# A change to a kernel

A Trainium2 kernel in raw Bass. Each change is traced through the code before it is run; then its result is given, and at the end why.

## The inputs

From the reference program:

~~~python
D_MODEL = 1024
BATCH = 1
SEQ = 2048
DEPTH = 1
D_MIX = D_MODEL
A_WIDTH = D_MIX // 2
A_GROUPS = 4
A_CH = A_WIDTH // A_GROUPS
CHUNK = 128
SB_WIDTH = D_MIX - A_WIDTH
SB_HEADS = 8
SB_HEAD_DIM = SB_WIDTH // SB_HEADS
QBLK = 128
IN_WIDTH = 2 * A_WIDTH + 3 * SB_WIDTH
MEM_LEN = 256
X_HEADS = 4
X_HEAD_DIM = D_MODEL // X_HEADS
N_GROUPS = 4
EXPERTS_PER_GROUP = 8
N_EXPERTS = N_GROUPS * EXPERTS_PER_GROUP
TOP_K = 2
D_EXPERT = D_MODEL // 2
MOE_BLOCK = 128
EPS = 1e-6
kernel_name = "hybrid_gmlp_stickbreak_hiermoe_trunk"
_drawn_inputs = setup_inputs
def setup_inputs(seed: int = 0) -> dict:
    key = jax.random.key(seed)
    ks = jax.random.split(key, 32)
    f32 = jnp.float32
    n = lambda k, shape, s: jax.random.normal(k, shape, f32) * s
    gain = lambda k, shape: 1.0 + 0.05 * jax.random.normal(k, shape, f32)
    L, D = DEPTH, D_MODEL
    return {
        "x": jax.random.normal(ks[0], (BATCH, SEQ, D), f32),
        "mem": jax.random.normal(ks[1], (BATCH, MEM_LEN, D), f32),
        "norm_mix": gain(ks[2], (L, D)),
        "w_in": n(ks[3], (L, D, IN_WIDTH), D ** -0.5),
        "v_norm": gain(ks[4], (L, A_GROUPS, A_CH)),
        "w_spatial": n(ks[5], (L, A_GROUPS, CHUNK, CHUNK), CHUNK ** -0.5),
        "b_spatial": gain(ks[6], (L, A_GROUPS, CHUNK)),
        "out_norm_a": gain(ks[7], (L, A_WIDTH)),
        "out_norm_b": gain(ks[8], (L, SB_WIDTH)),
        "w_out": n(ks[9], (L, D_MIX, D), D_MIX ** -0.5),
        "norm_cross": gain(ks[10], (L, D)),
        "norm_mem": gain(ks[11], (L, D)),
        "w_xq": n(ks[12], (L, D, D), D ** -0.5),
        "w_xk": n(ks[13], (L, D, D), D ** -0.5),
        "w_xv": n(ks[14], (L, D, D), D ** -0.5),
        "w_xo": n(ks[15], (L, D, D), D ** -0.5),
        "norm_moe": gain(ks[16], (L, D)),
        "w_group": n(ks[17], (L, D, N_GROUPS), D ** -0.5),
        "b_group": n(ks[18], (L, N_GROUPS), 0.01),
        "w_router": n(ks[19], (L, D, N_EXPERTS), D ** -0.5),
        "b_router": n(ks[20], (L, N_EXPERTS), 0.01),
        "w1": n(ks[21], (L, N_EXPERTS, D, D_EXPERT), D ** -0.5),
        "w3": n(ks[22], (L, N_EXPERTS, D, D_EXPERT), D ** -0.5),
        "w2": n(ks[23], (L, N_EXPERTS, D_EXPERT, D), D_EXPERT ** -0.5),
        "norm_final": gain(ks[24], (D,)),
    }
def setup_inputs(seed=0):
    import zlib
    import numpy as np
    out = dict(_drawn_inputs(seed))
    spreads = {}
    factors = {'norm_cross': 5.245,
     'norm_mem': 4.79,
     'b_group': 33.108,
     'b_router': 33.081,
     'norm_moe': 5.006}
    for name, (base, spread) in spreads.items():
        noise = np.random.default_rng([zlib.crc32(name.encode()), seed]).standard_normal(out[name].shape)
        drawn = base * np.exp(spread * noise) if base else spread * noise
        out[name] = __import__('jax').numpy.asarray(drawn.astype(out[name].dtype))
    for name, factor in factors.items():
        out[name] = (out[name] * factor).astype(out[name].dtype)
    return out
~~~

## The kernel

This version passes the check below. Parts that the changes do not touch are left out, as marked.

~~~python
import numpy as np
import concourse.bass as bass
from concourse import mybir
from concourse.alu_op_type import AluOpType as ALU
from contextlib import ExitStack
ACT = mybir.ActivationFunctionType
AX = mybir.AxisListType
F32 = mybir.dt.float32
F32R = mybir.dt.float32r
BF16 = mybir.dt.bfloat16
I32 = mybir.dt.int32
U32 = mybir.dt.uint32
U8 = mybir.dt.uint8
P = 128
BANK = 512
LINE, LINE_AT = 512, 192
EPS = 1e-6
class Scope:
    def __init__(self, nc, stack, stage):
        self.nc, self.stack, self.stage, self.sems = nc, stack, stage, []
        stack.callback(self.close)
# ... lines 22 to 29 left out
    def sbuf(self, name, shape, dtype=F32):
        if dtype == F32R:
            self.line_up()
        return self.stack.enter_context(self.nc.sbuf_tensor(f"{self.stage}_{name}", shape, dtype))
    def two_views(self, name, shape):
        self.line_up()
        at = self.next_at()
        cut = self.sbuf(name, shape, F32R)
        return cut, self.over(f"{name}_raw", shape, F32, at)
    def next_at(self):
        return -(-self.nc.sbuf_base // 32) * 32
    def over(self, name, shape, dtype, at):
        return self.nc.alloc_sbuf_tensor_at(f"{self.stage}_{name}", shape, dtype, offset=at)
    def psum(self, name, shape, dtype=F32):
        return self.stack.enter_context(self.nc.psum_tensor(f"{self.stage}_{name}", shape, dtype))
    def sem(self, name):
        self.sems.append(self.nc.alloc_semaphore(f"{self.stage}_{name}"))
        return self.sems[-1]
# ... lines 48 to 54 left out
    for _ in range(count):
        pe.matmul(out, ident, ident, start=True, stop=True)
def wait_past(engine, sem, count):
    if not isinstance(count, int) or count > 0:
        engine.wait_ge(sem, count)
def project(nc, x, gain, w_in, v_gain, w_spatial, b_spatial, out_gain, ident, half, ident_bf, above, first_heads, qt, kt, v, ya, parked):
    tokens, width = x.shape
    tiles, rows = tokens // P, width // P
    groups, chan = v_gain.shape
# ... lines 64 to 66 left out
    U, G, Q, K, V = range(5)
# ... lines 68 to 87 left out
    Z_SLOTS, X_SLOTS, OUT_SLOTS = 4, 3, 3
    with ExitStack() as stack:
        s = Scope(nc, stack, "proj")
        at = first_heads.at
# ... lines 92 to 98 left out
        at = s.next_at()
        xs = s.sbuf("xs", [P, X_SLOTS, width])
# ... lines 101 to 105 left out
        at = s.next_at()
        gains = s.sbuf("gains", [P, width])
# ... lines 108 to 113 left out
        gated = s.sbuf("gated", [P, BANK])
        junk = s.sbuf("junk", [P, 2, width], BF16)
        stat = s.sbuf("stat", [P, tiles, 4])
# ... lines 117 to 123 left out
        x_loaded = [s.sem(f"x_loaded{i}") for i in range(X_SLOTS)]
# ... lines 125 to 127 left out
        filled, masked, gains_loaded, w_hi_done, w_lo_done = (
            s.sem(n) for n in ("filled", "masked", "gains_loaded", "w_hi_done", "w_lo_done"))
        squared, meaned, rooted, h_done, ht_done, hh_done, hl_done = (
            s.sem(n) for n in ("squared", "meaned", "rooted", "h_done", "ht_done", "hh_done", "hl_done"))
# ... lines 132 to 136 left out
        mixed, gate_done, y_squared, y_meaned, y_rooted, y_done = (
            s.sem(n) for n in ("mixed", "gate_done", "y_squared", "y_meaned", "y_rooted", "y_done"))
# ... lines 139 to 149 left out
                def load_x(t):
                    sp.dma_start(xs[:, t % X_SLOTS], x[t * P:(t + 1) * P, :]).then_inc(x_loaded[t % X_SLOTS], 16)
# ... lines 152 to 155 left out
                def store(n):
                    c, quad, f = units[n]
                    if c == V:
                        t, done = per * quad + f, values_before[n]
                        sp.wait_ge(v_copied, done + 1)
                        sp.dma_start(v[t * P:(t + 1) * P, :], v_out[:, done % 2]).then_inc(v_stored[done % 2], 16)
                    else:
                        done = heads_before[n]
                        sp.wait_ge(qk_lo, done + 1)
                        sp.dma_start((qt if c == Q else kt)[f, :, :, quad_cut(quad)].rearrange("a p t -> p a t"),
                                     as_f32(qk_out[:, done % OUT_SLOTS])).then_inc(qk_stored[done % OUT_SLOTS], 16)
# ... lines 167 to 170 left out
                def fetch(quad):
                    for part, h in enumerate((h_hi, h_lo)):
                        sp.dma_start(as_f32(h[:, quad % 2].rearrange("p r t -> p (r t)")), parked[quad, part]).then_inc(parked_in[quad % 2], 16)
# ... lines 174 to 258 left out
                def square(t):
                    act.wait_ge(x_loaded[t % X_SLOTS], 16 * (t // X_SLOTS + 1))
                    wait_past(act, squared, t - 1)
                    nc.scalar.activation(junk[:, t % 2], xs[:, t % X_SLOTS], ACT.Square, accum_out=stat[:, t, 0:1]).then_inc(squared, 1)
# ... lines 263 to 498 left out
        self.head_dim, self.tokens, self.per, self.chunks = head_dim, tokens, BANK // P, tokens // BANK
        s.line_up()
        self.at = s.next_at()
# ... lines 502 to 532 left out
def attend_stick(nc, qt, kt, v, loads, out_loads, ident, ident_bf, above, yb_t):
    pairs, head_dim, tokens = qt.shape[0], qt.shape[2] // 2, qt.shape[3]
    tiles = tokens // P
# ... lines 536 to 549 left out
    SLOTS, W_SLOTS, T_SLOTS, LEFTS = 4, 8, 6, 4
# ... lines 551 to 573 left out
            def _(pool):
                nc.gpsimd.memset(left[:, :, P::P], 1.0).then_inc(left_set, 1)
                nc.gpsimd.memset(any_row[:], 1.0).then_inc(left_set, 1)
                pool.wait_ge(left_set, 2)
                for n, (_, i, c, side, keys, _, _) in enumerate(units):
                    pool.wait_ge(take_done, n + 1)
                    pool.wait_ge(scanned, n + 1)
                    taken = weight[:, n % W_SLOTS, 0:keys]
                    after = left[:, (2 * i + side) % LEFTS, c * BANK + 1:c * BANK + keys + 1]
                    nc.gpsimd.tensor_tensor(taken, taken, after, ALU.mult).then_inc(weight_done, 1)
# ... lines 584 to 716 left out
    slots, width = loads.slots, loads.width
    tiles, rows, early = slots // P, width // P, loads.EARLY
# ... lines 719 to 748 left out
            def _(sp):
                sp.dma_start(wk_rest[:], w_k[early * P:, :].rearrange("(r p) c -> p r c", p=P)).then_inc(rest_loaded, 16)
                for i in range(2):
                    cut = slice(i * rows // 2, (i + 1) * rows // 2)
                    sp.dma_start(wv[:, cut], w_v.rearrange("(r p) c -> p r c", p=P)[:, cut]).then_inc(wv_loaded[i], 16)
                ahead.load_first(sp)
                for i in range(OutLoads.SLOTS):
                    sp.wait_ge(loads.x1_stored[i], 16 * len(range(i, out_tiles, OutLoads.SLOTS)))
            @block.gpsimd
            def _(pool):
                consts.build(nc, pool)
# ... lines 760 to 830 left out
    def __init__(self, s, ya, yb_gain, w_out, x):
        self.ya, self.gain, self.w_out, self.x = ya, yb_gain, w_out, x
        self.rows, self.width = w_out.shape[0] // P, w_out.shape[1]
        self.w_lo, self.w_raw = s.two_views("out_w", [P, self.rows, self.width])
        self.gains = s.sbuf("out_gains", [P, BANK // P])
        self.ys = s.sbuf("out_ys", [P, self.SLOTS, BANK])
        self.xs_at = s.next_at()
        self.xs = s.sbuf("out_xs", [P, self.SLOTS, self.width])
        self.w_loaded = [s.sem(f"out_w_loaded{r}") for r in range(self.rows)]
        self.gains_loaded = s.sem("out_gains_loaded")
        self.y_loaded, self.x_loaded = ([s.sem(f"out_{n}_loaded{i}") for i in range(self.SLOTS)] for n in "yx")
    def load_y(self, sp, t):
        sp.dma_start(self.ys[:, t % self.SLOTS], self.ya[t * P:(t + 1) * P, :]).then_inc(self.y_loaded[t % self.SLOTS], 16)
    def load_x(self, sp, t):
        sp.dma_start(self.xs[:, t % self.SLOTS], self.x[t * P:(t + 1) * P, :]).then_inc(self.x_loaded[t % self.SLOTS], 16)
# ... lines 846 to 857 left out
        self.mem, self.gain, self.w_k = mem, gain, w_k
        self.slots, self.width = mem.shape
        self.tiles, self.rows = self.slots // P, self.width // P
        size = 4 * self.width
        self.at = nc.sbuf_top // 32 * 32 - (self.tiles + 1 + self.EARLY) * size
        self.ms = s.over("mem_ms", [P, self.tiles, self.width], F32, self.at)
        self.gains = s.over("mem_gains", [P, self.width], F32, self.at + self.tiles * size)
        self.wk = s.over("mem_wk", [P, self.EARLY, self.width], F32, self.at + (self.tiles + 1) * size)
        self.stat = s.sbuf("mem_stat", [P, self.tiles, 4])
        self.loaded, self.wk_loaded = s.sem("mem_loaded"), s.sem("mem_wk_loaded")
        self.x1_stored = [s.sem(f"x1_stored{i}") for i in range(OutLoads.SLOTS)]
        self.squared, self.meaned, self.rooted, self.normed = (s.sem(f"mem_{n}") for n in ("squared", "meaned", "rooted", "normed"))
# ... lines 870 to 873 left out
    def square(self, nc, act, junk):
        act.wait_ge(self.loaded, 32)
        for n in range(self.tiles):
            nc.scalar.activation(junk[:, n], self.ms[:, n], ACT.Square, accum_out=self.stat[:, n, 0:1]).then_inc(self.squared, 1)
    def root(self, nc, pool, half):
        pool.wait_ge(self.meaned, 1)
        nc.gpsimd.tensor_tensor(self.stat[:, :, 2], self.stat[:, :, 1], half[:, 0:self.tiles], ALU.pow).then_inc(self.rooted, 1)
    def mean(self, nc, dve):
        dve.wait_ge(self.squared, self.tiles)
        nc.vector.tensor_scalar(self.stat[:, :, 1], self.stat[:, :, 0], 1.0 / self.width, EPS, ALU.mult, ALU.add).then_inc(self.meaned, 1)
# ... lines 884 to 888 left out
def project_out(nc, loads, yb_t, memory, ident, half, x1):
    tokens, width = x1.shape
    tiles, rows, pairs = tokens // P, width // P, yb_t.shape[1]
# ... lines 892 to 894 left out
    with ExitStack() as stack:
# ... lines 896 to 902 left out
        stat = s.sbuf("stat", [P, tiles, 2])
        junk = s.sbuf("junk", [P, memory.tiles, width], BF16)
# ... lines 905 to 908 left out
        w_lo, w_raw, ys, xs = loads.w_lo, loads.w_raw, loads.ys, loads.xs
        ones_set, w_hi_done, w_lo_done = s.sem("ones_set"), s.sem("w_hi_done"), s.sem("w_lo_done")
        b_hi, b_lo, a_hi, a_lo, t_done = (s.sem(n) for n in ("b_hi", "b_lo", "a_hi", "a_lo", "t_done"))
        squared, summed, totalled, meaned, rooted = (s.sem(n) for n in ("squared", "summed", "totalled", "meaned", "rooted"))
        z_done, added = s.sem("z_done"), s.sem("added")
        stored = memory.x1_stored
# ... lines 915 to 919 left out
        with nc.Block() as block:
# ... lines 921 to 934 left out
            def _(pool):
                nc.gpsimd.memset(ones[:], 1.0).then_inc(ones_set, 1)
                for t in range(tiles):
                    pool.wait_ge(meaned, t + 1)
                    nc.gpsimd.tensor_tensor(stat[:, t, 1:2], stat[:, t, 0:1], half[:, 0:1], ALU.pow).then_inc(rooted, 1)
                    if t == MEMORY_AT:
                        memory.root(nc, pool, half)
            @block.scalar
            def _(act):
# ... lines 944 to 952 left out
                def cut_w(these):
                    for r, bank in these:
                        act.wait_ge(loads.w_loaded[r], 16)
                        if r >= rows - pairs:
                            act.wait_ge(loads.gains_loaded, 16)
                            cut = nc.scalar.activation(w_hi[:, r, banks[bank]], w_raw[:, r, banks[bank]], ACT.Copy,
                                                       scale=loads.gains[:, r - rows + pairs:r - rows + pairs + 1])
# ... lines 960 to 976 left out
            def _(dve):
# ... lines 978 to 1000 left out
                def add(t, bank, part):
# ... lines 1002 to 1078 left out
class CrossLoads:
    def __init__(self, s, w_q, w_o):
        self.w_q, self.w_o = w_q, w_o
        self.xs = s.sbuf("cross_xs", [P, 2, w_q.shape[1]])
        self.work = s.sbuf("cross_work", [P, 4, w_q.shape[1]])
        self.wq_loaded = [s.sem(f"wq_loaded{i}") for i in range(2)]
        self.wo_loaded = [s.sem(f"wo_loaded{i}") for i in range(2)]
    def load_wq(self, sp, n):
        sp.dma_start(self.xs[:, n % 2], self.w_q[n * P:(n + 1) * P, :]).then_inc(self.wq_loaded[n % 2], 16)
# ... lines 1088 to 1090 left out
    def load_first(self, sp):
        for n in range(2):
            self.load_wq(sp, n)
# ... lines 1094 to 1100 stand in the diff
    heads = width // slots
    per_head = rows // heads
    n_group, n_logit = w_group.shape[1], logits.shape[2]
    scale = (width // heads) ** -0.5
    with ExitStack() as stack:
# ... lines 1106 to 1108 left out
        at = s.next_at()
# ... lines 1110 to 1118 left out
        xs, work = ahead.xs, ahead.work
        p_sb, x2_sb, hm_sb = work[:, 0], work[:, 1], work[:, 2]
        hm_t = work[:, 3].rearrange("p (r t) -> p r t", t=P)
        p_hi, p_lo = p_parts[:, 0], p_parts[:, 1]
        junk = s.sbuf("junk", [P, width], BF16)
# ... lines 1124 to 1129 stand in the diff
        x_ps = s.psum("x_ps", [P, width])
        wq_loaded, wo_loaded = ahead.wq_loaded, ahead.wo_loaded
        x_loaded = [s.sem(f"x_loaded{i}") for i in range(2)]
        names = ("consts_loaded gains_loaded wt_done wt_act wt_dve sk_done sk_cut sk_ready vo_done vo_cut vo_ready "
                 "res_loaded x2_stored hm_stored squared meaned rooted h_done ht_done hh_done hl_done scored maxed negated exped "
# ... lines 1135 to 1154 left out
        def there(b, lag):
            return not isinstance(b, int) or 0 <= b + lag < tiles
        with nc.Block() as block:
            @block.sync
            def _(sp):
                def load_x(t, slot):
                    sp.dma_start(xs[:, slot], x1[bass.ds(t * P, P), :]).then_inc(x_loaded[slot], 16)
# ... lines 1162 to 1175 left out
                sp.dma_start(b_logit[:, 0:n_group], b_group.partition_broadcast(P)).then_inc(consts_loaded, 16)
                sp.dma_start(b_logit[:, n_group:], b_router.partition_broadcast(P)).then_inc(consts_loaded, 16)
                sp.dma_start(w_logit[:, :, 0:n_group], w_group.rearrange("(r p) c -> p r c", p=P)).then_inc(consts_loaded, 16)
# ... lines 1179 to 1185 stand in the diff
                        sp.wait_ge(hm_done, b)
                        sp.dma_start(hm[bass.ds((b - 1) * P, P), :], hm_sb).then_inc(hm_stored, 16)
                        if there(b, 0):
                            sp.wait_ge(x2_stored, 16 * b)
                            load_residual(b)
                    if there(b, 2) and there(b, 4):
                        sp.wait_ge(ht_done, b + 3)
                        load_x(b + 4, slot)
# ... lines 1194 to 1204 stand in the diff
                        pool.wait_ge(m_meaned, b)
                        nc.gpsimd.tensor_tensor(m_stat[:, 2:3], m_stat[:, 1:2], half[:, 0:1], ALU.pow).then_inc(m_rooted, 1)
                    if there(b, 3):
                        root(b + 3)
                rounds(pool, step)
            @block.scalar
            def _(act):
# ... lines 1212 to 1216 left out
                def square(t, slot, nth):
                    act.wait_ge(x_loaded[slot], 16 * nth)
                    wait_past(act, h_done, t)
                    wait_past(act, m_squared, t - 3)
                    nc.scalar.activation(junk[:], xs[:, slot], ACT.Square, accum_out=stat[:, 0:1]).then_inc(squared, 1)
# ... lines 1222 to 1276 left out
            def _(dve):
# ... lines 1278 to 1291 left out
                count = [0]
# ... lines 1293 to 1453 left out
        tiles, experts = logits.shape[1], logits.shape[2] - n_group
        self.logits, self.consts, self.n_group, self.experts, self.most = logits, consts, n_group, experts, most
        self.at = at
        def place(name, shape, dtype=F32):
# ... lines 1458 to 1472 left out
        self.end = at
    def choose(self, nc, link, first, count):
        n_group, experts = self.n_group, self.experts
# ... lines 1476 to 1506 left out
    def __init__(self, s, tiles, experts, blocks):
        self.tiles, self.blocks = tiles, blocks
        self.far = 2 * tiles * P
        self.index = s.sbuf("index", [P, experts])
        self.lanes = s.sbuf("lanes", [P, P])
        self.lane = s.sbuf("lane", [P, 1])
        self.token = s.sbuf("token", [P, tiles])
        self.block_no = s.sbuf("block_no", [P, blocks])
        self.ones = s.sbuf("ones", [P, P], BF16)
        self.before = s.sbuf("before", [P, P], BF16)
        self.built = s.sem("built")
# ... lines 1518 to 1531 left out
        self.w1, self.w3, self.w2, self.hm = w1, w3, w2, hm
        self.width, self.hidden = w1.shape[1], w1.shape[2]
        self.rows, self.h_rows = self.width // P, self.hidden // P
        self.chunk = 2 * self.hidden
        self.set_size, self.w2_size = self.rows * self.chunk, self.h_rows * self.width
        s.line_up()
        self.at = s.next_at()
# ... lines 1539 to 1541 left out
        self.lo_at = s.next_at()
# ... lines 1543 to 1549 left out
        self.xg_cleared, self.listed, self.list_seen, self.gathered = (s.sem(n) for n in ("xg_cleared", "listed", "list_seen", "gathered"))
# ... lines 1551 to 1555 left out
        w, at = (self.w1, i) if i < self.rows // 2 else (self.w3, i - self.rows // 2)
# ... lines 1557 to 1575 left out
        nc.gpsimd.indirect_dma_start(out=self.xg[:], out_offset=None, in_=self.hm,
                                     in_offset=bass.IndirectOffsetOnAxis(ap=self.now[:].bitcast(U32), axis=0),
                                     bounds_check=self.hm.shape[0] - 1, oob_is_err=False).then_inc(self.gathered, 16)
def route(nc, logits, n_group, consts, picks, store, ident, slot_rows, slot_gates, block_end, block_expert, block_kind):
    tiles, n_logit = logits.shape[1], logits.shape[2]
    experts = n_logit - n_group
    blocks = slot_rows.shape[1]
    DEPTH, CHUNK = 2, 8
    with ExitStack() as stack:
# ... lines 1585 to 1616 left out
        marked, weighed, gated, slotted = s.sem("marked"), s.sem("weighed"), s.sem("gated"), s.sem("slotted")
# ... lines 1618 to 1621 left out
        with nc.Block(no_gpsimd_drain=True) as block:
            @block.sync
            def _(sp):
                for i in range(store.rows):
                    store.load_w13(sp, 0, i)
                for i in range(store.rows):
                    sp.wait_ge(store.w13_loaded[i], 16)
                    store.load_w13(sp, 1, i)
                for i in range(store.h_rows):
                    store.load_w2(sp, 0, i)
            @block.vector
            def _(dve):
                count = [0]
# ... lines 1635 to 1665 left out
                link(nc.vector.tensor_copy(dest_part[:, 0], dest_row[:]), "rows")
# ... lines 1667 to 1682 left out
                link(nc.vector.tensor_scalar(slot_rows[:], slot_ps[:, 0], float(consts.far), None, ALU.add), "slot_rows")
# ... lines 1684 to 1693 left out
            def _(pool):
                nc.gpsimd.memset(store.xg[:], 0.0).then_inc(store.xg_cleared, 1)
                pool.wait_ge(stepped, marks["slot_rows"])
                pool.wait_ge(store.xg_cleared, 1)
                store.gather(nc, pool, 0, slot_rows, None)
            @block.scalar
            def _(act):
# ... lines 1701 to 1707 left out
                for n in range(pairs):
# ... lines 1709 to 1713 left out
                    nc.scalar.activation(in_block[:, c % DEPTH, at, 1], equal[:, c % DEPTH, at], ACT.Copy,
                                         scale=gates[:, k, first + at:first + at + 1]).then_inc(gated, 1)
            @block.tensor
            def _(pe):
# ... lines 1718 to 1729 left out
                nc.tensor.matmul(row_ps[:], expert_col[:], ident, start=True, stop=True).then_inc(rowed, 1)
                keep_busy(nc.tensor, slot_ps[:].rearrange("p k b -> p (k b)")[:, 0:P], ident, 20)
                for n in range(pairs):
                    c, at = n // CHUNK, n % CHUNK
                    pe.wait_ge(marked, 2 * c + 2)
                    pe.wait_ge(weighed, c + 1)
# ... lines 1736 to 1757 stand in the diff
    set_size, chunk, w2_size = store.set_size, store.chunk, store.w2_size
    w13_hi, w13_lo, w2_hi, w2_lo, w2_raw, xg = store.w13_hi, store.w13_lo, store.w2_hi, store.w2_lo, store.w2_raw, store.xg
    w13_loaded, w2_loaded, w13_ready, gathered = store.w13_loaded, store.w2_loaded, store.w13_ready, store.gathered
    w2_at = store.w2_at
    LEAD = 1
    with ExitStack() as stack:
# ... lines 1764 to 1769 left out
        y_sb = s.sbuf("y", [P, width])
# ... lines 1771 to 1773 left out
        h_ps = s.psum("h_ps", [P, h_rows, P])
# ... lines 1775 to 1783 stand in the diff
            used = blocks_in_use(engine)
            step(0, True, True)
# ... lines 1786 to 1792 stand in the diff
                kind = engine.value_load(block_kind[0:1, bass.ds(b, 1)], min_val=0, max_val=2)
                with engine.If(kind == 0):
                    step(b, False, True, None, False, False)
                with engine.Else():
                    with engine.If(kind == 1):
                        e = engine.value_load(block_expert[0:1, bass.ds(b, 1)], min_val=0, max_val=experts - 1)
                        step(b, False, True, e, True, True)
# ... lines 1800 to 1805 stand in the diff
            def _(sp):
                def blocks_before(e):
                    return sp.value_load(block_end[0:1, bass.ds(e - 1, 1)], min_val=1, max_val=n_blocks)
                def next_w13(e):
                    sp.wait_ge(up_done, blocks_before(e - 1))
                    sp.sem_inc(w13_free, 1)
# ... lines 1812 to 1814 left out
                def next_w2(e, first):
                    if not first:
                        sp.wait_ge(y_done, blocks_before(e - 1))
                        sp.sem_inc(w2_free, 1)
# ... lines 1819 to 1823 left out
                with sp.Fori(3, experts) as e:
# ... lines 1825 to 1846 stand in the diff
                                                 bounds_check=tokens - 1, oob_is_err=False).then_inc(stored, 16)
                used = blocks_in_use(pool)
# ... lines 1849 to 1861 stand in the diff
                act.sem_inc(y_scaled, LEAD)
# ... lines 1863 to 1865 left out
                def high_x(b):
                    act.wait_ge(xt_done, b + 1)
                    if not isinstance(b, int) or b:
                        act.wait_ge(up_done, b)
# ... lines 1870 to 1874 left out
                def step(b, first, more, e, with_w13, with_w2):
# ... lines 1876 to 1890 left out
                    if not first:
                        act.wait_ge(y_done, b)
                        act.wait_ge(y_free, b)
# ... lines 1894 to 1896 left out
                        last.then_inc(y_scaled, 1)
                    if more:
                        act.wait_ge(ht_done, b + 1)
                        nc.scalar.copy(h_hi[:], h_ps[:]).then_inc(hh_done, 1)
                    if with_w2:
# ... lines 1902 to 1908 stand in the diff
                    for i in these:
# ... lines 1910 to 1918 left out
                def step(b, first, more, e, with_w13, with_w2):
                    if with_w13:
                        cut_w13(e + 1, range(0, 6))
                    if more:
# ... lines 1923 to 1926 left out
                        nc.vector.tensor_tensor(h_sb[:], u_ps[:], g_sb[:], ALU.mult).then_inc(gated, 1)
# ... lines 1928 to 1930 left out
                    if more:
                        dve.wait_ge(hh_done, b + 1)
                        nc.vector.tensor_tensor(h_lo[:], h_ps[:], as_f32(h_hi[:]), ALU.subtract).then_inc(hl_done, 1)
                    if with_w2:
                        for i in range(h_rows):
# ... lines 1936 to 1941 stand in the diff
                    pe.wait_ge(gathered, 16 * (b + 1))
                    if not isinstance(b, int) or b:
# ... lines 1944 to 1953 left out
                def step(b, first, more):
# ... lines 1955 to 1972 left out
                    if not first:
                        before = expert_of(b - 1)
# ... lines 1975 to 1984 left out
                        last.then_inc(y_done, 1)
                    if more:
                        pe.wait_ge(gated, b + 1)
                        for r in range(h_rows):
                            last = nc.tensor.transpose(h_ps[:, r], h_sb[:, r * P:(r + 1) * P], ident)
# ... lines 1990 to 2047 stand in the diff
    tiles, rows, slots = tokens // P, width // P, mem.shape[1]
    half_width, head_dim = width // 2, 64
    heads = half_width // head_dim
    n_group, experts, top_k = w_group.shape[2], w1.shape[1], 2
    n_blocks = (tokens * top_k - experts) // P + experts
    qt = nc.dram_tensor("qt_scratch", [heads // 2, 2, 2 * head_dim, tokens], F32).ap()
    kt = nc.dram_tensor("kt_scratch", [heads // 2, 2, 2 * head_dim, tokens], F32).ap()
    parked = nc.dram_tensor("parked_scratch", [2, 2, P, rows * BANK], F32).ap()
    v = nc.dram_tensor("v_scratch", [tokens, half_width], F32).ap()
    ya = nc.dram_tensor("ya_scratch", [tokens, half_width], F32).ap()
# ... lines 2058 to 2063 stand in the diff
        slot_rows = s.sbuf("slot_rows", [P, n_blocks + 3], I32)
        slot_gates = s.sbuf("slot_gates", [P, n_blocks + 3])
# ... lines 2066 to 2072 stand in the diff
            consts = RouteConstants(b, tiles, experts, n_blocks + 3)
            memory = MemLoads(b, nc, mem[0], norm_mem[0], w_xk[0])
            with ExitStack() as mixing:
                m = Scope(nc, mixing, "mix")
# ... lines 2077 to 2084 left out
                project_out(nc, out_loads, yb_t, memory, ident[:], half, x1)
            with ExitStack() as crossing:
                c = Scope(nc, crossing, "kv")
                key_t, value_t = c.sbuf("key_t", [P, rows, slots]), c.sbuf("value_t", [P, rows, slots])
# ... lines 2089 to 2100 stand in the diff
def kernel(**inputs):
    import concourse.bacc as bacc
# ... lines 2103 to 2113 left out
~~~

## The check

Each version is built for the chip and then run in the instruction-level simulator with its race detector on. The run must end, and the outputs must be finite and agree with the reference within bounds. A version can fail by a data race, a semaphore race, a deadlock, NaN or inf, wrong values, a read of memory that it has not written, or a refusal by the build. The simulator fills memory that was never written with NaN and refuses most reads of bytes that still belong to an earlier tile.

## Change 1, to the kernel above

~~~diff
--- before.py
+++ after.py
@@ -1094,7 +1094,7 @@
         for n in (0, 2):
             self.load_wo(sp, n)
 def attend_memory(nc, x1, gain_q, ahead, key_t, value_t, gain_moe, w_group, w_router, b_group, b_router,
-                  ident, half, x2, hm, logits, consts):
+                  ident, half, x2, hm, late, logits, consts):
     tokens, width = x1.shape
     tiles, rows = tokens // P, width // P
     slots = key_t.shape[2]
@@ -1124,6 +1124,8 @@
         stat = s.sbuf("stat", [P, 4])
         m_stat = s.sbuf("m_stat", [P, 4])
         soft_stat = s.sbuf("soft_stat", [P, 4, heads])
+        zeros = s.sbuf("zeros", [P, width // 2])
+        zeros_set, zeros_stored = s.sem("zeros_set"), s.sem("zeros_stored")
         h_ps = s.psum("h_ps", [P, rows, P])
         s_ps = s.psum("s_ps", [P, rows, P])
         z_ps = s.psum("z_ps", [P, width])
@@ -1179,7 +1181,11 @@
                 sp.dma_start(w_logit[:, :, n_group:], w_router.rearrange("(r p) c -> p r c", p=P)).then_inc(consts_loaded, 16)
                 sp.wait_ge(vo_done, rows)
                 load_residual(0)
+                sp.wait_ge(zeros_set, 1)
                 def step(b, slot):
+                    if there(b, 0):
+                        for part in range(2):
+                            sp.dma_start(late[bass.ds(b * P, P), part * width // 2:(part + 1) * width // 2], zeros[:]).then_inc(zeros_stored, 16)
                     if there(b, -1):
                         sp.wait_ge(added, b)
                         sp.dma_start(x2[bass.ds((b - 1) * P, P), :], x2_sb).then_inc(x2_stored, 16)
@@ -1194,11 +1200,13 @@
                 rounds(sp, step)
                 sp.wait_ge(x2_stored, 16 * tiles)
                 sp.wait_ge(hm_stored, 16 * tiles)
+                sp.wait_ge(zeros_stored, 32 * tiles)
             @block.gpsimd
             def _(pool):
                 def root(t):
                     pool.wait_ge(meaned, t + 1)
                     nc.gpsimd.tensor_tensor(stat[:, 2:3], stat[:, 1:2], half[:, 0:1], ALU.pow).then_inc(rooted, 1)
+                nc.gpsimd.memset(zeros[:], 0.0).then_inc(zeros_set, 1)
                 root(0)
                 def step(b, slot):
                     if there(b, -1):
@@ -1736,22 +1744,92 @@
                     pe.wait_ge(gated, n + 1)
                     nc.tensor.matmul(slot_ps[:].rearrange("p k b -> p (k b)"), in_slot[:, c % DEPTH, at],
                                      in_block[:, c % DEPTH, at].rearrange("p k b -> p (k b)"), start=n == 0, stop=n == pairs - 1).then_inc(slotted, 1)
-class FinishLoads:
-    GROUP = 4
-    def __init__(self, s, x2, gain):
-        self.s, self.x2, self.gain = s, x2, gain
+class Finish:
+    GROUP, LATE = 4, 2
+    def __init__(self, s, store, x2, late, gain, out):
+        self.x2, self.late, self.gain, self.out = x2, late, gain, out
         self.tiles, self.width = x2.shape[0] // P, x2.shape[1]
-        self.gains_loaded = s.sem("end_gains_loaded")
-        self.x_loaded = [s.sem(f"end_x_loaded{i}") for i in range(self.GROUP)]
-    def over_weights(self, store):
-        self.xs = self.s.over("end_xs", [P, self.tiles, self.width], F32, store.at)
-        self.gains = self.s.over("end_gains", [P, self.width], F32, store.lo_at)
-        self.end = store.lo_at + 4 * self.width
-    def load_gains(self, sp):
+        assert store.w1.shape[0] % 2 == 0
+        row, room = 4 * self.width, 4 * store.set_size
+        in_hi = room // row
+        in_lo = in_hi - self.LATE - 3
+        self.room = in_hi + in_lo
+        at = store.lo_at + in_lo * row
+        self.hi = s.over("end_hi", [P, in_hi, self.width], F32, store.at)
+        self.lo = s.over("end_lo", [P, in_lo, self.width], F32, store.lo_at)
+        self.gains = s.over("end_gains", [P, self.width], F32, at)
+        self.again = s.over("end_again", [P, self.LATE + 1, self.width], F32, at + row)
+        self.junk = s.over("end_junk", [P, self.width], BF16, at + (2 + self.LATE) * row)
+        self.count = self.tiles + self.LATE
+        self.stat = s.over("end_stat", [P, 3, self.count], F32, at + (2 + self.LATE) * row + row // 2)
+        self.rows = s.over("end_rows", [P, self.LATE], I32, at + (2 + self.LATE) * row + row // 2 + 12 * -(-self.count // 8) * 8)
+        self.loaded = [s.sem(f"end_loaded{i}") for i in range(self.room)]
+        self.stored = [s.sem(f"end_stored{i}") for i in range(self.room)]
+        (self.gains_loaded, self.squared, self.meaned, self.rooted, self.done, self.rows_listed, self.rows_seen, self.landed, self.late_stored, self.taken, self.summed) = (
+            s.sem(f"end_{n}") for n in ("gains_loaded", "squared", "meaned", "rooted", "done", "rows_listed", "rows_seen", "landed", "late_stored", "taken", "summed"))
+        self.put = [s.sem(f"end_put{i}") for i in range(self.LATE)]
+        self.fetched = [s.sem(f"end_fetched{i}") for i in range(self.LATE + 1)]
+    def tile(self, n):
+        if n >= self.tiles:
+            return self.again[:, n - self.tiles]
+        n %= self.room
+        in_hi = self.hi.shape[1]
+        return self.hi[:, n] if n < in_hi else self.lo[:, n - in_hi]
+    def groups(self):
+        return [range(n, n + self.GROUP) for n in range(0, self.tiles, self.GROUP)] + [range(n, n + 1) for n in range(self.tiles, self.count)]
+    def load(self, sp, n):
+        sp.dma_start(self.tile(n), self.x2[n * P:(n + 1) * P, :]).then_inc(self.loaded[n % self.room], 16)
+    def load_and_store(self, sp):
         sp.dma_start(self.gains[:], self.gain.partition_broadcast(P)).then_inc(self.gains_loaded, 16)
-    def load_x(self, sp, n):
-        sp.dma_start(self.xs[:, n], self.x2[n * P:(n + 1) * P, :]).then_inc(self.x_loaded[n % self.GROUP], 16)
-def run_experts(nc, store, finish, slot_rows, slot_gates, block_end, block_expert, block_kind, n_blocks, ident, x2):
+        for n in range(self.room):
+            self.load(sp, n)
+        for n in range(self.tiles):
+            sp.wait_ge(self.done, n + 1)
+            sp.dma_start(self.out[n * P:(n + 1) * P, :], self.tile(n)).then_inc(self.stored[n % self.room], 16)
+            before = n - self.GROUP
+            if before >= 0 and before + self.room < self.tiles:
+                sp.wait_ge(self.stored[before], 16)
+                self.load(sp, before + self.room)
+    def square(self, nc, act, n):
+        if n < self.tiles:
+            act.wait_ge(self.loaded[n % self.room], 16 * (n // self.room + 1))
+        else:
+            act.wait_ge(self.summed, (1, 3)[n - self.tiles])
+        wait_past(act, self.squared, n)
+        nc.scalar.activation(self.junk[:], self.tile(n), ACT.Square, accum_out=self.stat[:, 0, n:n + 1]).then_inc(self.squared, 1)
+    def add(self, nc, to, what, done):
+        nc.vector.tensor_tensor(self.again[:, to], self.again[:, to], what, ALU.add).then_inc(done, 1)
+    def mean(self, nc, dve, g):
+        of = self.groups()[g]
+        dve.wait_ge(self.squared, of[-1] + 1)
+        nc.vector.tensor_scalar(self.stat[:, 1, of[0]:of[-1] + 1], self.stat[:, 0, of[0]:of[-1] + 1], 1.0 / self.width, EPS,
+                                ALU.mult, ALU.add).then_inc(self.meaned, 1)
+    def root(self, nc, pool, half, g):
+        of = self.groups()[g]
+        pool.wait_ge(self.meaned, g + 1)
+        nc.gpsimd.tensor_tensor(self.stat[:, 2, of[0]:of[-1] + 1], self.stat[:, 1, of[0]:of[-1] + 1], half[:, 0:len(of)], ALU.pow).then_inc(self.rooted, 1)
+    def scale(self, nc, dve, g):
+        dve.wait_ge(self.rooted, g + 1)
+        for n in self.groups()[g]:
+            nc.vector.scalar_tensor_tensor(out=self.tile(n), in0=self.tile(n), scalar=self.stat[:, 2, n:n + 1], in1=self.gains[:],
+                                           op0=ALU.mult, op1=ALU.mult).then_inc(self.done, 1)
+    def list_rows(self, nc, pool, i, slot_rows, b):
+        nc.gpsimd.tensor_copy(self.rows[:, i:i + 1], slot_rows[:, bass.ds(b, 1)]).then_inc(self.rows_listed, 1)
+        pool.wait_ge(self.rows_listed, i + 1)
+    def scatter_late(self, nc, y_sb):
+        nc.gpsimd.indirect_dma_start(out=self.late, out_offset=bass.IndirectOffsetOnAxis(ap=self.rows[:, 0:1].bitcast(U32), axis=0),
+                                     in_=y_sb, in_offset=None, compute_op=ALU.add,
+                                     bounds_check=self.x2.shape[0] - 1, oob_is_err=False).then_inc(self.late_stored, 16)
+    def fetch(self, nc, to, of, i):
+        nc.gpsimd.indirect_dma_start(out=self.again[:, to], out_offset=None, in_=of,
+                                     in_offset=bass.IndirectOffsetOnAxis(ap=self.rows[:, i:i + 1].bitcast(U32), axis=0),
+                                     bounds_check=self.x2.shape[0] - 1, oob_is_err=False).then_inc(self.fetched[to], 16)
+    def put_late(self, nc, pool, i):
+        pool.wait_ge(self.done, self.tiles + i + 1)
+        nc.gpsimd.indirect_dma_start(out=self.out, out_offset=bass.IndirectOffsetOnAxis(ap=self.rows[:, i:i + 1].bitcast(U32), axis=0),
+                                     in_=self.again[:, i], in_offset=None,
+                                     bounds_check=self.x2.shape[0] - 1, oob_is_err=False).then_inc(self.put[i], 16)
+def run_experts(nc, store, finish, slot_rows, slot_gates, block_end, block_expert, block_kind, n_blocks, ident, half, x2):
     experts, width, hidden = store.w1.shape
     tokens = store.hm.shape[0]
     rows, h_rows = store.rows, store.h_rows
@@ -1775,9 +1853,9 @@
         y_ps = s.psum("y_ps", [P, width])
         w13_free, w2_free = s.sem("w13_free"), s.sem("w2_free")
         (w2_cut, w2_ready, xt_done, xh_done, xl_done, g_done, up_done, silu_done,
-         gated, ht_done, hh_done, hl_done, y_done, y_free, y_scaled, rows_listed, rows_seen, stored, all_stored) = (
+         gated, ht_done, hh_done, hl_done, y_done, y_free, y_scaled, rows_listed, rows_seen, stored) = (
             s.sem(n) for n in ("w2_cut w2_ready xt_done xh_done xl_done g_done up_done "
-                               "silu_done gated ht_done hh_done hl_done y_done y_free y_scaled rows_listed rows_seen stored all_stored").split())
+                               "silu_done gated ht_done hh_done hl_done y_done y_free y_scaled rows_listed rows_seen stored").split())
         def blocks_in_use(engine):
             return engine.value_load(block_end[0:1, experts - 1:experts], min_val=experts, max_val=n_blocks)
         def rounds(engine, step):
@@ -1786,7 +1864,7 @@
             with engine.Fori(1, used) as b:
                 step(b, False, True)
             step(used, False, False)
-        def cutting_rounds(engine, step):
+        def cutting_rounds(engine, step, before_last=None):
             used = blocks_in_use(engine)
             step(0, True, True, 0, True, True)
             with engine.Fori(1, used) as b:
@@ -1800,6 +1878,8 @@
                     with engine.Else():
                         step(b, False, True, experts - 1, False, True)
                     engine.nop()
+            if before_last:
+                before_last()
             step(used, False, False, None, False, False)
         with nc.Block(no_gpsimd_drain=True) as block:
             @block.sync
@@ -1825,22 +1905,19 @@
                     next_w13(e)
                     next_w2(e - 1, False)
                 next_w2(experts - 1, False)
-                sp.wait_ge(all_stored, 1)
-                for n in range(finish.GROUP):
-                    finish.load_x(sp, n)
-                    if n == 0:
-                        finish.load_gains(sp)
+                sp.wait_ge(up_done, blocks_before(experts - 1))
+                sp.sem_inc(w13_free, 1)
+                sp.wait_ge(finish.landed, blocks_in_use(sp))
+                sp.sem_inc(w13_free, 1)
+                finish.load_and_store(sp)
             @block.gpsimd
             def _(pool):
                 def gather(b):
                     store.gather(nc, pool, b, slot_rows, xt_done)
-                def scatter(b):
-                    if not isinstance(b, int):
-                        pool.wait_ge(stored, 16 * b)
-                        pool.sem_inc(y_free, 1)
-                    pool.wait_ge(y_scaled, b + LEAD + 1)
+                def scatter(b, upto):
+                    pool.wait_ge(y_scaled, upto + LEAD)
                     nc.gpsimd.tensor_copy(rows_now[:], slot_rows[:, bass.ds(b, 1)]).then_inc(rows_listed, 1)
-                    pool.wait_ge(rows_listed, b + 1)
+                    pool.wait_ge(rows_listed, upto)
                     pool.sem_inc(rows_seen, 1)
                     nc.gpsimd.indirect_dma_start(out=x2, out_offset=bass.IndirectOffsetOnAxis(ap=rows_now[:].bitcast(U32), axis=0),
                                                  in_=y_sb[:], in_offset=None, compute_op=ALU.add,
@@ -1849,13 +1926,35 @@
                 gather(1)
                 gather(2)
                 gather(3)
-                scatter(0)
-                with pool.Fori(1, used) as b:
+                pool.sem_inc(finish.landed, finish.LATE)
+                with pool.Fori(1, used - 1) as b:
+                    scatter(b - 1, b)
                     gather(b + 3)
-                    scatter(b)
-                pool.wait_ge(gathered, 16 * used + 48)
-                pool.wait_ge(stored, 16 * used)
-                pool.sem_inc(all_stored, 1)
+                    pool.wait_ge(stored, 16 * b)
+                    pool.sem_inc(y_free, 1)
+                    pool.sem_inc(finish.landed, 1)
+                pool.wait_ge(up_done, pool.value_load(block_end[0:1, experts - 2:experts - 1], min_val=1, max_val=n_blocks))
+                pool.sem_inc(finish.rows_seen, 1)
+                finish.list_rows(nc, pool, 0, slot_rows, used - 2)
+                finish.list_rows(nc, pool, 1, slot_rows, used - 1)
+                finish.fetch(nc, 0, x2, 0)
+                finish.fetch(nc, 1, x2, 1)
+                pool.wait_ge(y_scaled, used + LEAD - 1)
+                pool.sem_inc(finish.rows_seen, 1)
+                finish.scatter_late(nc, y_sb[:])
+                pool.wait_ge(finish.late_stored, 16)
+                finish.fetch(nc, 2, finish.late, 1)
+                pool.wait_ge(finish.taken, 1)
+                pool.sem_inc(y_free, 1)
+                for g in range(len(finish.groups()) - finish.LATE):
+                    finish.root(nc, pool, half, g)
+                pool.wait_ge(gathered, 16 * used + 32)
+                for n in range(finish.room):
+                    pool.wait_ge(finish.stored[n], 16 * len(range(n, finish.tiles, finish.room)))
+                for i in range(finish.LATE):
+                    finish.root(nc, pool, half, len(finish.groups()) - finish.LATE + i)
+                    finish.put_late(nc, pool, i)
+                    pool.wait_ge(finish.put[i], 16)
             @block.scalar
             def _(act):
                 act.sem_inc(y_free, 1)
@@ -1902,7 +2001,12 @@
                         for i in range(h_rows):
                             act.wait_ge(w2_loaded[i], 16 * (e + 1))
                             nc.scalar.copy(w2_hi[:, i], w2_raw[:, w2_at(e, i)]).then_inc(w2_cut, 1)
-                cutting_rounds(act, step)
+                def square_first():
+                    for n in range(8):
+                        finish.square(nc, act, n)
+                cutting_rounds(act, step, square_first)
+                for n in range(8, finish.count):
+                    finish.square(nc, act, n)
             @block.vector
             def _(dve):
                 def cut_w13(e, these):
@@ -1936,6 +2040,27 @@
                             dve.wait_ge(w2_cut, h_rows * e + i + 1)
                             nc.vector.tensor_tensor(w2_lo[:, w2_at(e, i)], w2_raw[:, w2_at(e, i)], as_f32(w2_hi[:, i]), ALU.subtract).then_inc(w2_ready, 1)
                 cutting_rounds(dve, step)
+                used = blocks_in_use(dve)
+                groups = len(finish.groups())
+                dve.wait_ge(finish.fetched[0], 16)
+                dve.wait_ge(y_scaled, used + LEAD - 1)
+                finish.add(nc, 0, y_sb[:], finish.taken)
+                dve.wait_ge(finish.taken, 1)
+                dve.sem_inc(finish.summed, 1)
+                dve.wait_ge(finish.gains_loaded, 16)
+                finish.mean(nc, dve, 0)
+                finish.mean(nc, dve, 1)
+                finish.scale(nc, dve, 0)
+                for i in range(1, 3):
+                    dve.wait_ge(finish.fetched[i], 16)
+                finish.add(nc, 1, finish.again[:, 2], finish.summed)
+                dve.wait_ge(finish.summed, 2)
+                dve.wait_ge(y_scaled, used + LEAD)
+                finish.add(nc, 1, y_sb[:], finish.summed)
+                for g in range(2, groups):
+                    finish.mean(nc, dve, g)
+                    finish.scale(nc, dve, g - 1)
+                finish.scale(nc, dve, groups - 1)
             @block.tensor
             def _(pe):
                 def transpose_x(b):
@@ -1990,58 +2115,6 @@
                         last.then_inc(ht_done, 1)
                 rounds(pe, step)
                 pe.sem_inc(xt_done, 2)
-def finish_norm(nc, loads, half, out):
-    tiles, width, GROUP = loads.tiles, loads.width, loads.GROUP
-    gains, xs, gains_loaded, x_loaded = loads.gains, loads.xs, loads.gains_loaded, loads.x_loaded
-    with ExitStack() as stack:
-        s = Scope(nc, stack, "end")
-        s.sbuf("weights", [P, (loads.end - s.next_at()) // 4])
-        junk = s.sbuf("junk", [P, 2, width], BF16)
-        stat = s.sbuf("stat", [P, 3, tiles])
-        stored = [s.sem(f"stored{i}") for i in range(GROUP)]
-        squared, meaned, rooted, done = (s.sem(n) for n in ("squared", "meaned", "rooted", "done"))
-        with nc.Block() as block:
-            @block.sync
-            def _(sp):
-                for n in range(GROUP, tiles):
-                    sp.wait_ge(x_loaded[n % GROUP], 16 * (n // GROUP))
-                    loads.load_x(sp, n)
-            @block.gpsimd
-            def _(pool):
-                for n in range(tiles):
-                    pool.wait_ge(meaned, n + 1)
-                    nc.gpsimd.tensor_tensor(stat[:, 2, n:n + 1], stat[:, 1, n:n + 1], half[:, 0:1], ALU.pow).then_inc(rooted, 1)
-            @block.scalar
-            def _(act):
-                def store(n):
-                    act.wait_ge(done, n + 1)
-                    act.dma_start(out[n * P:(n + 1) * P, :], xs[:, n]).then_inc(stored[n % GROUP], 16)
-                for n in range(tiles):
-                    act.wait_ge(x_loaded[n % GROUP], 16 * (n // GROUP + 1))
-                    if n >= 2:
-                        act.wait_ge(squared, n - 1)
-                    nc.scalar.activation(junk[:, n % 2], xs[:, n], ACT.Square, accum_out=stat[:, 0, n:n + 1]).then_inc(squared, 1)
-                    if n >= 2:
-                        store(n - 2)
-                store(tiles - 2)
-                store(tiles - 1)
-                for i in range(GROUP):
-                    act.wait_ge(stored[i], 16 * tiles // GROUP)
-            @block.vector
-            def _(dve):
-                def mean(n):
-                    dve.wait_ge(squared, n + 1)
-                    nc.vector.tensor_scalar(stat[:, 1, n:n + 1], stat[:, 0, n:n + 1], 1.0 / width, EPS, ALU.mult, ALU.add).then_inc(meaned, 1)
-                def scale(n):
-                    dve.wait_ge(rooted, n + 1)
-                    nc.vector.scalar_tensor_tensor(out=xs[:, n], in0=xs[:, n], scalar=stat[:, 2, n:n + 1], in1=gains[:],
-                                                   op0=ALU.mult, op1=ALU.mult).then_inc(done, 1)
-                mean(0)
-                dve.wait_ge(gains_loaded, 16)
-                for n in range(1, tiles):
-                    mean(n)
-                    scale(n - 1)
-                scale(tiles - 1)
 def build_trunk(nc, x, mem, norm_mix, w_in, v_norm, w_spatial, b_spatial, out_norm_a, out_norm_b, w_out, norm_cross, norm_mem,
                 w_xq, w_xk, w_xv, w_xo, norm_moe, w_group, b_group, w_router, b_router, w1, w3, w2, norm_final, out):
     tokens, width = x.shape[1], x.shape[2]
@@ -2058,6 +2131,7 @@
     x1 = nc.dram_tensor("x1_scratch", [tokens, width], F32).ap()
     x2 = nc.dram_tensor("x2_scratch", [tokens, width], F32).ap()
     hm = nc.dram_tensor("hm_scratch", [tokens, width], F32).ap()
+    late = nc.dram_tensor("late_scratch", [tokens, width], F32).ap()
     with ExitStack() as stack:
         s = Scope(nc, stack, "all")
         ident, half = s.sbuf("ident", [P, P]), s.sbuf("half", [P, 8])
@@ -2066,7 +2140,6 @@
         block_end = s.sbuf("block_end", [P, experts], I32)
         block_expert = s.sbuf("block_expert", [P, n_blocks + 3], I32)
         block_kind = s.sbuf("block_kind", [P, n_blocks + 3], I32)
-        finish = FinishLoads(s, x2, norm_final)
         with ExitStack() as before_moe:
             b = Scope(nc, before_moe, "pre")
             logits = b.sbuf("logits", [P, tiles, n_group + experts])
@@ -2089,12 +2162,11 @@
                 ahead = CrossLoads(c, w_xq[0], w_xo[0])
                 project_memory(nc, memory, w_xk[0], w_xv[0], ident[:], consts, key_t, value_t, ahead, tiles)
                 picks = attend_memory(nc, x1, norm_cross[0], ahead, key_t, value_t, norm_moe[0], w_group[0], w_router[0],
-                              b_group[0], b_router[0], ident[:], half, x2, hm, logits, consts)
+                              b_group[0], b_router[0], ident[:], half, x2, hm, late, logits, consts)
             store = ExpertStore(Scope(nc, before_moe, "moe"), w1[0], w3[0], w2[0], hm)
-            finish.over_weights(store)
+            finish = Finish(s, store, x2, late, norm_final, out[0])
             route(nc, logits, n_group, consts, picks, store, ident[:], slot_rows, slot_gates, block_end, block_expert, block_kind)
-            run_experts(nc, store, finish, slot_rows, slot_gates, block_end, block_expert, block_kind, n_blocks, ident[:], x2)
-        finish_norm(nc, finish, half, out[0])
+            run_experts(nc, store, finish, slot_rows, slot_gates, block_end, block_expert, block_kind, n_blocks, ident[:], half, x2)
 _INS = ["x", "mem", "norm_mix", "w_in", "v_norm", "w_spatial", "b_spatial", "out_norm_a", "out_norm_b", "w_out", "norm_cross",
         "norm_mem", "w_xq", "w_xk", "w_xv", "w_xo", "norm_moe", "w_group", "b_group", "w_router", "b_router", "w1", "w3", "w2",
         "norm_final"]
~~~

### Trace

1. Diff in order.
 - `attend_memory` gains `late`, a `zeros` tile [P, 512], and semaphores `zeros_set` and `zeros_stored`. Pool memsets `zeros`; SP stores it twice per tile into `late`.
 - `FinishLoads` becomes `Finish`: tiles laid over `store.at` and `store.lo_at`, with slots, row indices, `again`, and new semaphores.
 - `run_experts` drops `all_stored`. The Pool scatter loop stops two blocks early, and the last two blocks go through `late`, `again` and `put`. Act gets `square_first`; DVE gets a tail of means and scales; SP gets `load_and_store`.
 - `finish_norm` and its block are removed. `build_trunk` adds `late_scratch` and builds `Finish` after the store.

2. Zeroing `late`. SP waits `zeros_set` 1, and Pool's memset gives it before `root(0)`. The column cuts are 0:512 and 512:1024, each matching `zeros`. The x2 store uses `there(b, -1)` for row block b-1 and must cover 16 tiles, and the new `there(b, 0)` covers b = 0..15. That makes 2*16 DMAs of 16, so 512, equal to `32 * tiles`. The final wait is for the full sum, so sharing one semaphore among DMAs in flight is harmless here.

3. Sizes in `Finish`. rows = 1024/128 = 8, chunk = 2*512 = 1024, set_size = 8192 elements, or 32768 bytes. With row = 4096 bytes, in_hi = 8 and in_lo = 8-2-3 = 3, so `self.room` = 11 while `tiles` = 16. In the low region: tiles occupy 0..12288, gains to 16384, `again` (3 rows) to 28672, junk to 30720, stat 3*18*4 = 216 bytes, then rows at 30720+288 = 31008, 8 bytes long. The end, 31016, is below 32768, so all of it fits in one set.

4. Is that set free when overwritten? Expert 31 uses the odd set if sets alternate, which the even-count assert suggests (the placement lines are left out). SP waits `up_done` at `block_end[30]`, and Pool waits for the same count before `list_rows`. Those matmuls follow the cuts of expert 30. Ordered, on what is printed.

5. Pool loop. Trip b=1: `scatter(0, 1)` waits `y_scaled` 2, which is LEAD plus one scaled block; `gather(4)`; `stored` 16; `y_free` becomes 2. Last trip b = used-2: block used-3 is scattered, gather(used+1) is issued, and `y_free` becomes used-1. Could the gather block Act? The old order was also scatter(b-1), gather(b+3), then the `stored` wait and `y_free` increment, so `y_free` stands at b during that gather in both. Gathers now number used+2 in all, agreeing with `16 * used + 32`. `landed` = 2 + (used-2) = used, matching SP's wait.

6. The late blocks. `fetch` 0 and 1 read x2 after every other scatter has met its `stored` wait. The last two blocks may share a token: `scatter_late` adds block used-2 into `late`, `late_stored` 16 is awaited, and `fetch` 2 picks those rows up for block used-1. The second `put` follows the wait on the first, so the complete value wins. Padding rows are out of bounds (`far` = 4096), leaving old weight bytes in `again`, which `put_late` does not store.

7. `y_free` tail. Act's step(used) needs `used`: 1 + (used-2) + 1 from Pool after `taken`. DVE gives `taken` once `fetched[0]` is 16 and `y_scaled` is used, that is, block used-2 scaled at Act's step(used-1). Act meanwhile squares tiles 0..7, all loaded by SP's first `range(self.room)`. No cycle so far.

8. DVE tail, first trips. `mean(0)` waits squared 4 and `mean(1)` waits 8; both come from `square_first`. Pool's `root(0)` follows, then `scale(0)` gives `done` = 4. The adds raise `summed` to 2 and, after Act's step(used), to 3.

9. Next trip, g = 2: `finish.mean(nc, dve, g)` comes before `finish.scale(nc, dve, g - 1)`. Group 2 is range(8, 12), so `dve.wait_ge(self.squared, of[-1] + 1)` asks for 12. Act squares 8, 9 and 10 from the initial loads. For n = 11: `act.wait_ge(self.loaded[n % self.room], 16 * (n // self.room + 1))` is `loaded[0]` ≥ 32. Who supplies the second 16?

10. Only `load_and_store` issues that load. `range(self.room)` covers 0..10. In its second loop, `self.load(sp, before + self.room)` loads tile 11 when `before` = 0, which is n = n_store = 4 (`before = n - self.GROUP`, GROUP = 4). That trip begins with `sp.wait_ge(self.done, n + 1)`, so `done` ≥ 5. At this point `done` is 4, from `scale(0)` alone. The fifth increment comes from `scale(1)`, which the DVE issues only after `mean(2)` passes.

11. The cycle is thus: DVE `mean(2)` waits for squared 12; Act waits for tile 11; SP waits for done 5; DVE's `scale(1)` stands behind `mean(2)`. Can anything break it? `done` is incremented only in `scale`; `squared` only in `square`, in program order; `loaded[0]` only by loads of tiles 0 and 11. Pool's roots wait on `meaned` and add to none of these. With room at 12 or more, tile 11 would not need a refill, but 8+3 gives 11. The hang does not depend on timing or on data.

12. Remaining places. `half` has 8 columns, enough for 4. Waits on register counts before DMAs are followed by a `sem_inc`. Final stores are awaited per slot through `len(range(n, tiles, room))`: 2 for slots 0..4 and 1 for the rest, consistent. The removed `finish_norm` waits have replacements in these.

13. Weighing. The overlays, the shared-token path and the counts close on printed lines. The refill order against the two-group pipeline does not: four instruction streams reach steps 8 to 10 on every schedule and stop there. No earlier certain fault was found; unseen layout lines leave only a small chance of something met sooner. The forecast is a deadlock near the end of the expert block, before any wrong value could be compared.

Verdict before the run: it deadlocks (chance of passing: 3 in 100).

### Result

The version deadlocked.

~~~text
DeadlockException: Deadlock detected!
simulate(): machine quiescent with 19 timeline(s) still parked — deadlock:
  core 0 I-19103: parked on SemWait { wait: SyncWait { sync_type: semaphore, id: 154, ant_name: Some("all_end_done"), wait_mode: sem_ge_imm, wait_value: Some(5), wait_reg: None }, receive_overhead_ns: 0 }
  core 0 I-19268: parked on SemWait { wait: SyncWait { sync_type: semaphore, id: 152, ant_name: Some("all_end_meaned"), wait_mode: sem_ge_imm, wait_value: Some(3), wait_reg: None }, receive_overhead_ns: 35 }
  core 0 I-19634: parked on SemWait { wait: SyncWait { sync_type: semaphore, id: 128, ant_name: Some("all_end_loaded0"), wait_mode: sem_ge_imm, wait_value: Some(32), wait_reg: None }, receive_overhead_ns: 4 }
  core 0 I-19982: parked on SemWait { wait: SyncWait { sync_type: semaphore, id: 151, ant_name: Some("all_end_squared"), wait_mode: sem_ge_imm, wait_value: Some(12), wait_reg: None }, receive_overhead_ns: 7 }
[cut]
~~~

## Trying a fix

Step 11 found this cycle: `all_end_squared` 12 is `mean(2)`, `all_end_loaded0` 32 is tile 11, `all_end_done` 5 is SP's trip 4; `all_end_meaned` 3 is `root(2)`, a follower. The refill needs only `stored[0]`, so moving it ahead of the `done` wait keeps the DVE pipeline.

~~~diff
--- before.py
+++ after.py
@@ -1785,10 +1785,10 @@
             self.load(sp, n)
         for n in range(self.tiles):
-            sp.wait_ge(self.done, n + 1)
-            sp.dma_start(self.out[n * P:(n + 1) * P, :], self.tile(n)).then_inc(self.stored[n % self.room], 16)
             before = n - self.GROUP
             if before >= 0 and before + self.room < self.tiles:
                 sp.wait_ge(self.stored[before], 16)
                 self.load(sp, before + self.room)
+            sp.wait_ge(self.done, n + 1)
+            sp.dma_start(self.out[n * P:(n + 1) * P, :], self.tile(n)).then_inc(self.stored[n % self.room], 16)
     def square(self, nc, act, n):
         if n < self.tiles:
~~~

Tile 11 now needs `done` 4, which `scale(0)` gives; tiles 12 to 15 need at most `done` 8, given by `scale(1)` before `mean(3)`. Each refill still waits for the store of its slot's old tile, so no overwrite is freed and no count changes. Pool's later waits need only `scale(3)`, which precedes `scale(4)`. The remaining risk is a fault in the late-block path or the overlays that the hang hid. Chance of passing: 84 in 100.

The patched version passed the check.

The run confirms that the ring is gone and that the late path and overlays pass the simulator's check; the patched version was not run on a chip. The patch cures the fault. It adds one order: in trips 4 to 8 store n is issued only after store n - 4 has landed. "Pool's later waits need only `scale(3)`" is false: `put_late` waits `done` 17 and 18, from `scale(4)` and `scale(5)`. By the code, putting `scale(g - 1)` before `mean(g)` would also break the ring; that was not run.

## Why change 1 failed

A refill may wait only for `done` counts that the vector engine gives before it waits for the refilled tile. The old `finish_norm` gave each of 16 tiles its own slot, so no load waited on `done`. The rule comes from the code. No timing enters, so a chip would hang too; the Trainium skill's page on debugging hangs lists unsatisfiable waits as a cause (not run).

The trace in hindsight. The forecast was right, and steps 9 to 11 decided it. Recounted: room 11; `done` 4 after `scale(0)`; layout end 31016; gathers used + 2; `y_free` used - 1 after the Pool loop; `stored` counts 2 for slots 0 to 4. Step 12 is too broad where it says that waits on register counts before DMAs are followed by a `sem_inc`: `pool.wait_ge(gathered, 16 * used + 32)` has none between it and the `put` DMAs, which plays no part in this hang. Step 4 rested on left-out placement lines, and said so; step 13 is therefore too strong where it says that the overlays close on printed lines. The first result settles that the expert loop reached its tail; the patched version keeps the overlays and late path, so it removes doubt about those only as far as the simulator's check goes. No second fault was named, and none showed.

To carry over. When a tail reuses fewer slots than it has tiles, find for the first refilled tile which completion count its load waits for, and check that the engine giving that count does not first wait for that tile, either directly or through another engine's count, as `squared` is here.
